# A change to a kernel

A Trainium2 kernel in raw Bass. Each change is traced through the code before it is run; then its result is given, and at the end why.

## The inputs

From the reference program:

~~~python
D_MODEL = 1024
BATCH = 1
SEQ = 512
DEPTH = 2
PLE_DIM = 256
HEAD_DIM = 64
SB_WIDTH = D_MODEL // 4
SB_HEADS = SB_WIDTH // HEAD_DIM
MLA_WIDTH = D_MODEL // 2
MLA_HEADS = MLA_WIDTH // HEAD_DIM
MLA_NOPE_DIM = 64
MLA_ROPE_DIM = 32
MLA_V_DIM = HEAD_DIM
MLA_Q_RANK = 384
MLA_KV_RANK = 256
CONV_WIDTH = D_MODEL // 4
CONV_K = 3
MIX_WIDTH = SB_WIDTH + MLA_WIDTH + CONV_WIDTH
IN_SIZES = (SB_WIDTH, SB_WIDTH, SB_WIDTH,
            MLA_Q_RANK, MLA_KV_RANK, MLA_ROPE_DIM,
            CONV_WIDTH, CONV_WIDTH, CONV_WIDTH)
IN_WIDTH = sum(IN_SIZES)
D_FF = 2816
Q_BLOCK = 128
ROPE_BASE = 10000.0
EPS = 1e-6
NEG_INF = -1e30
N_HEADS_A = 12
N_KV_A = 4
IDX_HEADS = 8
IDX_DIM = 64
IDX_ROPE_DIM = 32
TOPK_MAX = 256
DIL_PATTERNS = ((128, 1), (512, 4), (2048, 16))
HEADS_PER_DIL = 4
N_MEM_HEADS = 4
MEM_TOKENS = 256
D_FF_2 = ((8 * D_MODEL // 3 + 255) // 256) * 256
BLK = 128
ROPE_THETA = 10000.0
NEG = -1e30
A_IN = sum(A_SIZES)
B_IN = sum(B_SIZES)
def setup_inputs(seed=0):
    out = dict(first_inputs(seed))
    for name, value in second_inputs(seed + 1).items():
        if name != "x":
            out[name + "_2"] = value
    return out
def setup_inputs(seed=0):
    import zlib
    import numpy as np
    out = dict(_drawn_inputs(seed))
    spreads = {}
    factors = {'g_mla_q': 6.565,
     'g_mla_kv': 4.512,
     'g_ple_pre': 3.488,
     'l0_norm_mix_2': 7.922,
     'l0_norm_mem_2': 8.0,
     'l0_norm_ffn_2': 7.766,
     'l1_norm_mix_2': 8.0,
     'l1_norm_mem_2': 22.373,
     'l1_norm_ffn_2': 21.551}
    for name, (base, spread) in spreads.items():
        noise = np.random.default_rng([zlib.crc32(name.encode()), seed]).standard_normal(out[name].shape)
        drawn = base * np.exp(spread * noise) if base else spread * noise
        out[name] = __import__('jax').numpy.asarray(drawn.astype(out[name].dtype))
    for name, factor in factors.items():
        out[name] = (out[name] * factor).astype(out[name].dtype)
    return out
~~~

## The kernel

This version passes the check below. Parts that the changes do not touch are left out, as marked.

~~~python
from contextlib import ExitStack, contextmanager
import numpy as np
import concourse.bass as bass
from concourse import mybir
P = 128
D, S, DEPTH = 1024, 512, 2
KD = D // P
QB = S // P
PLE = 256
HD = 64
FF = 2816
KF = FF // P
# ... lines 13 to 64 left out
    def full(self, s, k=1):
        self.items[s.name] = self.items.get(s.name, 0) + k
        return self._value(s) + self.credit.get(s.name, 0)
# ... lines 68 to 86 left out
def program(nc, A, trips):
    ctx = ExitStack()
    at = [-(-nc.sbuf_base // 32) * 32]
# ... lines 90 to 123 left out
    stat = sb("stat", [P, 8, 4])
# ... lines 125 to 128 left out
    raw = [sb(f"raw{j}", [P, TILES * P], offset=o) for j, o in enumerate(slot_at)]
    WL = [sb(f"WL{j}", [P, TILES * P], F32R, offset=o) for j, o in enumerate(slot_at)]
    WH = [sb(f"WH{j}", [P, TILES * P], F32R, offset=o + 4 * KB) for j, o in enumerate(slot_at)]
# ... lines 132 to 146 left out
    VMEM = {"dsa": sb("VMEMa", [P, MB, 4 * HD], offset=ar + 80 * KB), "dil": sb("VMEMb", [P, MB, 4 * HD], offset=ar + 48 * KB)}
    exch = sb("exch", [P, NE], offset=ar + 44 * KB)
    ST = sb("ST", [P, 2, 2, 4 * QB], offset=ar + 44 * KB + 1088)
    XT = sb("XT", [P, 2, 2, 4 * QB], offset=ar + 44 * KB + 1344)
    XD = sb("XD", [P, 2, 2, 4 * QB], offset=ar + 44 * KB + 1600)
    XM = sb("XM", [P, 2, QB, 2 * 4 * QB], offset=ar + 44 * KB + 1856)
    XN = sb("XN", [P, 2, 4 * QB], offset=ar + 44 * KB + 2880)
    XF = sb("XF", [P, 2, 4 * QB], offset=ar + 44 * KB + 3008)
    OH = {"dsa": sb("OHa", [P, KD, S], F32R, offset=ar + 56 * KB), "dil": sb("OHb", [P, KD // 2, S], F32R, offset=ar + 56 * KB), "mla": HH}
    OL = {"dsa": sb("OLa", [P, KD, S], F32R, offset=ar + 16 * KB), "dil": sb("OLb", [P, KD // 2, S], F32R, offset=ar + 64 * KB), "mla": HL}
    OH["mem_dil"], OL["mem_dil"] = OH["dil"], OL["dil"]
    PH = sb("PH", [P, 2, S], F32R, offset=HHo + 12 * KB)
    PL = sb("PL", [P, 2, S], F32R, offset=HLo + 12 * KB)
    PRAW = sb("PRAW", [P, 2, S], offset=HLo + 8 * KB)
    NRAW = sb("NRAW", [P, KD, MEM], offset=Yo)
    PR = sb("PR", [P, 8 * S], offset=Yo)
    PR2 = sb("PR2", [P, 8 * S], offset=HLo)
    PRM = sb("PRM", [P, 8 * MEM], offset=SQo)
    PRT = {"mla": sb("PRTa", [P, 4 * S], offset=SQo)}
    PRT["dsa"] = PRT["dil"] = PRT["mem_dil"] = sb("PRTb", [P, 8 * S], offset=HHo)
    SBE = [sb("SBE0", [P, 2, S], offset=SQo), sb("SBE1", [P, 2, S], offset=ar + 52 * KB)]
    SBL = sb("SBL", [P, 2, 10 * P], offset=Yo)
    SBW = sb("SBW", [P, 2, 10 * P], offset=HHo + 4 * KB)
    POSI = sb("POSI", [P, S], I32, offset=HLo)
    POSF = sb("POSF", [P, S], offset=HLo + 2 * KB)
    ARG = sb("ARG", [P, 2, S], offset=HLo + 4 * KB)
    newF = sb("newF", [P, 2, S], offset=HHo)
    newI = sb("newI", [P, 2, S], offset=HHo + 4 * KB)
    PA, PB, PC, PD = (ctx.enter_context(nc.psum_tensor(f"ps{x}", [P, 2, S], F32)) for x in "ABCD")
    MS_Y, MS_X = PD[:, 0], PD[:, 1]
    credit = {}
    def sem(name, start=0):
        credit[name] = start
        return ctx.enter_context(nc.semaphore(name))
    landed = [sem(f"w_landed{j}") for j in range(RING + 2)]
    w_hi = sem("w_hi")
    w_split = sem("w_split")
    piece_used = sem("piece_used", AHEAD)
    x_in = [sem(f"x_in{k}") for k in range(4)]
    vec_in, cf_in, consts_in = sem("vec_in"), sem("cf_in"), sem("consts_in")
    consts_ok = sem("consts_ok")
    vec_ok = sem("vec_ok")
    dve_step = sem("dve_step")
    act_step = sem("act_step")
    x_ready, x_held = sem("x_ready"), sem("x_held")
    hh_ready, hl_ready = sem("hh_ready"), sem("hl_ready")
    sq_ready, sq_used = sem("sq_ready"), sem("sq_used", 2)
    xs_ready, xsum_ready = sem("xs_ready"), sem("xsum_ready")
    xms_ready = sem("xms_ready")
    rs_ready, ry_ready = sem("rs_ready"), sem("ry_ready")
    ysq_ready, yss_step, out_free = sem("ysq_ready"), sem("yss_step"), sem("out_free", 2)
    ms_ready = sem("ms_ready")
    gs_ready, sg_ready, hf_ready, hidh_ready, hid_ready = map(sem, ("gs_ready", "sg_ready", "hf_ready", "hidh_ready", "hid_ready"))
    gu_free = sem("gu_free")
    yb_ready = sem("yb_ready")
    pj_done = sem("pj_done", 2)
    vt_ready, vt_done = sem("vt_ready"), sem("vt_done", 2)
    z_ready, zl_ready, zsp_ready, e_ready, w_ready = map(sem, ("z_ready", "zl_ready", "zsp_ready", "e_ready", "w_ready"))
    sbo_ready = sem("sbo_ready")
    cv_ready = sem("cv_ready")
    oh_ready, ol_ready = sem("oh_ready"), sem("ol_ready")
    ch_ready, cl_ready = sem("ch_ready"), sem("cl_ready")
    rc_ready = sem("rc_ready")
    mla_done = sem("mla_done")
# ... lines 211 to 216 stand in the diff
    xm_ready, x_got, x_taken, xd_ready, xe_ready = map(sem, ("xm_ready", "x_got", "x_taken", "xd_ready", "xe_ready"))
    p_in, p_ready = sem("p_in"), sem("p_ready")
    em_done = sem("em_done")
    mem_in, late_in = sem("mem_in"), sem("late_in")
    pos_in, tab_saved = sem("pos_in"), sem("tab_saved")
    tab_arg, tab_ok = sem("tab_arg"), sem("tab_ok")
    out_done = sem("out_done")
    saved = {k: nc.dram_tensor(f"table_{k}", (P, 2, S), F32, kind="Internal").ap() for k in "FI"}
    ident, tri, onen = cf[:, C_ID:C_ID + P], cf[:, C_TRI:C_TRI + P], cf[:, C_ONEN:C_ONEN + P]
    W_AT = DEPTH * NV
    w_col = lambda c: VALL[:, W_AT + c:W_AT + c + 1]
    v_col = lambda c: VL[:, c:c + 1]
    C_CONV, C_SQ, C_SK, C_SV, C_CQ, C_KR = 0, 8, 10, 12, 14, 19
    MIX_CHUNKS = [C_CQ + i for i in range(6)] + [C_CONV + i for i in range(6)] + [C_SV, C_SV + 1, C_SQ, C_SK, C_SQ + 1, C_SK + 1]
    SB_V_AT, TURNED_AT = 15, 9
    def mla_rows():
        for c in range(MH // 2):
            for b in range(QB):
                for half in range(2):
                    h, n, cols = 2 * c + half, (b + 1) * P, slice(b * P, (b + 1) * P)
                    r, t = slice(64 * half, 64 * half + 64), slice(32 * (h % 4), 32 * (h % 4) + 32)
                    yield h, None, [(QM[r, c, cols], PROJ[r, c, 0:n], None, 0, 0, n),
                                    (QM[t, 4 + h // 4, cols], PROJ[t, C_KR, 0:n], mb[:, M_CAUSAL:M_CAUSAL + P], b * P, 0, n)], \
                        [VTM[:, j, h * HD:(h + 1) * HD] for j in range(b + 1)], cols
    def dsa_rows():
        for b in range(QB):
            for c in range(6):
                for half in range(2):
                    r = slice(64 * half, 64 * half + 64)
                    kv = 2 * (c // 3) + half
                    n = (b + 1) * P
                    yield 2 * c + half, PROJ[r, c, b * P:(b + 1) * P], \
                        [(PROJ[r, 6 + c // 3, 0:n], SEL[b][:, :], 0, 0, n)], \
                        [VT[:, 0, j, kv * HD:(kv + 1) * HD] for j in range(b + 1)], slice(c % 3 * P, (c % 3 + 1) * P)
    DIL_PAIRS = [(c, b) for c in range(2) for b in range(QB)]
    dil_bank = lambda j, x: (PA, PB)[j % 2][:, x]
    dil_first = lambda b: 0 if b > 0 else P
    dil_stat = lambda c, b, x: (2 * c + x) * QB + b
    dil_part = lambda b, g: slice(dil_first(b), 2 * P) if g == 0 else slice(2 * P, S)
    def dil_probs(j, x):
        i = 2 * j + x
        return (PR, PR2)[i // 8][:, i % 8 * S:(i % 8 + 1) * S]
    def dil_turns(j):
        b = DIL_PAIRS[j][1]
        return [(x, k) for x in range(2) for k in range(0 if b > 0 else 1, 4)]
    def dil_values(c, b, x, k):
        hc = slice((2 * c + x) * HD, (2 * c + x + 1) * HD)
        return (VT[:, 0, b - 1 + k, hc], slice(b * P, (b + 1) * P)) if k < 2 else (VT[:, k - 1, b, hc], slice(b, S, QB))
    dil_turned_at = lambda j, i: (j % 4 * 8 + i) * P
    dil_turn_bank = lambda t: (PC, PA)[t % 4 // 2][:, t % 2]
    def mem_rows(first_q, values):
        for c in range(2):
            for b in range(QB):
                for h in (2 * c, 2 * c + 1):
                    r = slice(64 * (h % 2), 64 * (h % 2) + 64)
                    yield h, PROJ[r, first_q + h // 2, b * P:(b + 1) * P], \
                        [(KVM[r, h // 2, :], None, 0, 0, MEM)], \
                        [values[:, j, h * HD:(h + 1) * HD] for j in range(MB)], slice(b * P, (b + 1) * P)
    CHUNKS = {"dsa": [10, 11, 12, 13, 14, 15] + list(range(10)) + [16, 17], "dil": list(range(IN_DIL))}
    QUERIES = {"dsa": [0, 1, 2, 3, 4, 5, 16, 17], "dil": [0, 1, 6, 7, 12, 13, 18, 19]}
    INDEX, FIRST_STEPS = 8, 9
    SELECTION = [(1, k) for k in range(FIRST_STEPS)]
    SELECTION += [(b, k) for k in range(2 * TOPK // 8) for b in (1, 2) if b == 2 or k >= FIRST_STEPS]
# ... lines 280 to 285 left out
    RAN = {"mla": lambda: list(mla_rows()), "dsa": lambda: list(mem_rows(16, VMEM["dsa"])) + list(dsa_rows()),
# ... lines 287 to 289 left out
    def out_groups(which):
        if which != "dsa":
# ... lines 292 to 305 left out
    START_FILL = {"mla": 2 * S - P, "dsa": 2 * S, "mem_dil": 2 * S}
    def score_bank(which, i):
        return (PA, PB)[i % 4 // 2][:, i % 2]
    def probs(which, i):
        if which == "mem_dil":
            return PRM[:, i % 8 * MEM:(i % 8 + 1) * MEM]
        return PR[:, i % 8 * S:(i % 8 + 1) * S]
# ... lines 313 to 315 left out
        at = pair % turned_slots(which) * 2 * S + block * P
# ... lines 317 to 319 left out
    def row_width(row):
        return max(seg[-2] + seg[-1] for seg in row[2])
# ... lines 322 to 326 left out
    def rope_list(which):
# ... lines 328 to 331 left out
        if which == "dsa":
            return [(PROJ[:, c], P, tabF, C_PFULL) for c in range(8)]
        return [(PROJ[:, 6 * g + c], P, tabF, C_PFULL) for g in range(3) for c in range(4)]
    def v_list(which):
# ... lines 336 to 339 left out
        if which == "dsa":
            return [([PROJ[:, 8 + c, b * P:(b + 1) * P] for b in range(QB)], VT[:, 0, :, c * P:(c + 1) * P]) for c in range(2)]
        if which in ("mem_dsa", "mem_dil"):
# ... lines 343 to 467 left out
    def _(pe):
# ... lines 469 to 536 left out
        def ffn(normed=True, embedding=False):
# ... lines 538 to 560 left out
            with n.loop(2):
                for m in range(4):
                    output_room(normed)
                    for q, tiles in enumerate(DOWN):
# ... lines 565 to 648 left out
        def to_tokens(which):
# ... lines 650 to 653 left out
            for v, tokens in enumerate(v_list(which)):
                to_token(tokens, v)
        def to_token(tokens, v):
            pe.wait_ge(vt_done, n.room(vt_done))
            for b, s in enumerate(tokens[0]):
                t = pe.transpose(PC[:, v % 2, b * P:(b + 1) * P], s, ident)
            t.then_inc(vt_ready, 1)
        def stick_breaking_and_latent_heads():
# ... lines 662 to 709 left out
            def turn_latents(c):
# ... lines 711 to 719 left out
                for b, src in enumerate(v_list("mla")[c][0]):
# ... lines 721 to 744 left out
        def rotate(ropes, first=0):
            for v, (src, rows, tab, perm) in enumerate(ropes):
                pe.wait_ge(rot_done, n.room(rot_done))
                pe.matmul(PC[0:rows, (first + v) % 2], cf[0:rows, perm:perm + rows], src[0:rows], start=True, stop=True).then_inc(rot_ready, 1)
        def dil_scores():
# ... lines 750 to 753 left out
            for j, (c, b) in enumerate(DIL_PAIRS):
# ... lines 755 to 758 left out
                for x, r in enumerate(rows):
                    pe.matmul(dil_bank(j, x)[:, dil_first(b):2 * P], PROJ[r, c, b * P:(b + 1) * P], PROJ[r, 2 + c, near],
                              start=True, stop=False, skip_group_check=True)
                for g in (1, 2):
                    for x, r in enumerate(rows):
# ... lines 764 to 772 left out
            n.full(p_exp, 2 * len(DIL_PAIRS))
        def dil_exchange():
            pe.wait_ge(xm_ready, n.full(xm_ready))
            for layout, at in ((0, E_TO_STEP), (1, E_TO_BLOCK)):
                mm = pe.matmul(MS_X[:, layout * P:(layout + 1) * P], exch[:, at:at + P], XM[:, layout].rearrange("p r n -> p (r n)"),
                               start=layout == 0, stop=layout == 1, skip_group_check=True)
            mm.then_inc(x_got, 1)
        def dil_weigh():
            base, out_base = n.now(pt_done), n.now(ol_ready)
            turns, weighed = 0, 0
            for j in range(len(DIL_PAIRS) + 2):
                if j < len(DIL_PAIRS):
                    blocks = dil_turns(j)
                    pe.wait_ge(p_norm, n.full(p_norm, 2))
                    for g, m in groups(len(blocks)):
                        pe.wait_ge(pt_done, base + max(turns - 3, 0))
                        for i, (x, k) in enumerate(blocks[g:g + m]):
                            t = pe.transpose(dil_turn_bank(turns)[:, i * P:(i + 1) * P], dil_probs(j, x)[:, k * P:(k + 1) * P], ident)
                        t.then_inc(pt_ready, 1)
                        turns += 1
                if j >= 2:
                    c, b = DIL_PAIRS[j - 2]
                    blocks = dil_turns(j - 2)
                    if j == 2:
                        pe.wait_ge(ol_ready, out_base)
                    weighed += len(groups(len(blocks)))
                    pe.wait_ge(pt_done, base + weighed)
                    for i in sorted(range(len(blocks)), key=lambda i: (blocks[i][1], blocks[i][0])):
                        x, k = blocks[i]
                        v, cols = dil_values(c, b, x, k)
                        at = dil_turned_at(j - 2, i)
                        mm = pe.matmul(PD[64 * x:64 * x + 64, c, cols], v, PRT["dil"][:, at:at + P], start=b == 0 and k == 1,
                                       stop=b == QB - 1 and k == 3, skip_group_check=True)
                    mm.then_inc(pv_done, 1)
            n.room(pt_done, turns)
            n.full(ol_ready, 2)
        def attend(which):
            pairs = pairs_of(which)
            ahead, late = ahead_of(which)
            pe.wait_ge(rot_done, n.now(rot_done))
            pe.wait_ge(vt_done, n.now(vt_done))
            exp_base, out_base, turned_base = n.now(p_exp), n.now(ol_ready), n.now(pt_done)
            turns, weighed, group = 0, 0, 0
            ends = [g[0] for g in out_groups(which)]
            def scores(j):
                if j == ahead and which in START_FILL:
                    keep_clock(PC[:, 0], START_FILL[which])
                if j >= ahead or which == "mem_dil":
                    pe.wait_ge(p_exp, exp_base + 2 * (j - ahead) + 2)
                if which == "dsa" and j >= MEM_PAIRS and (j - MEM_PAIRS) % 6 == 0:
                    pe.wait_ge(sel_ready, n.full(sel_ready))
                last = len(pairs[j][0][2]) - 1
                for s in range(last + 1):
                    for x, (h, q, segs, values, cols) in enumerate(pairs[j]):
                        qa, key, mask, at_mask, at_key, w = (q, *segs[s]) if q is not None else segs[s]
                        mm = pe.matmul(score_bank(which, 2 * j + x)[:, at_key:at_key + w], qa, key, start=s == 0,
                                       stop=s == last and mask is None, skip_group_check=True)
                for x, (h, q, segs, values, cols) in enumerate(pairs[j]):
                    for seg in segs:
                        mask, at_mask = seg[-4], seg[-3]
                        if mask is not None:
                            mm = pe.matmul(score_bank(which, 2 * j + x)[:, at_mask:at_mask + mask.shape[-1]], identb[:], mask,
                                           start=False, stop=True, skip_group_check=True)
                mm.then_inc(s_ready, 1)
            def turn_pair(j):
                nonlocal turns
                pe.wait_ge(p_norm, n.full(p_norm, 2))
                blocks = [probs(which, 2 * j + x)[:, b * P:(b + 1) * P] for x in range(2) for b in range(len(pairs[j][x][3]))]
                for g, m in groups(len(blocks)):
                    pe.wait_ge(pt_done, n.room(pt_done))
                    for b in range(m):
                        t = pe.transpose(PC[:, turns % 2, b * P:(b + 1) * P], blocks[g + b], ident)
                    t.then_inc(pt_ready, 1)
                    turns += 1
            def weigh(j):
                nonlocal weighed, group
                if j == 0:
                    pe.wait_ge(ol_ready, out_base)
                elif j in ends:
                    group += 1
                    if group >= 2:
                        pe.wait_ge(ol_ready, out_base + group - 1)
                weighed += len(groups(pair_blocks(pairs[j])))
                pe.wait_ge(pt_done, turned_base + weighed)
                blocks = len(pairs[j][0][3])
                for b in range(blocks):
                    for x, (h, q, segs, values, cols) in enumerate(pairs[j]):
                        o = PD[64 * x:64 * x + 64, group % 2, cols]
                        mm = pe.matmul(o, values[b], turned(which, j, x * blocks + b), start=b == 0, stop=b == blocks - 1,
                                       skip_group_check=True)
                mm.then_inc(pv_done, 1)
            for j in range(len(pairs) + late + 1):
                if j < len(pairs):
                    scores(j)
                if which == "mem_dil" and j == 1:
                    dil_exchange()
                if which == "mem_dil" and j == 6:
                    pe.wait_ge(x_taken, n.full(x_taken))
                if 0 <= j - late < len(pairs):
                    turn_pair(j - late)
                if j - late - 1 >= 0:
                    weigh(j - late - 1)
            n.full(p_exp, 2 * len(pairs))
            n.full(ol_ready, len(ends))
        def out_projection(which, normed=True):
            pe.wait_ge(ol_ready, n.now(ol_ready))
            pe.wait_ge(pt_done, n.now(pt_done))
            with n.loop(KD // 4):
                for j in range(4):
                    output_room(normed)
                    pe.wait_ge(w_split, n.full(w_split))
                    piece(next_slot(), PC[:, j % 2], OH[which], OL[which], KD)
            if normed:
                mean_square_y()
        def memory_squares(step):
            squares(KD, MEM, out=MS_Y, some=(2 * step, 2 * step + 1))
        def next_piece(p, between=()):
            pe.wait_ge(pj_done, n.room(pj_done))
            pe.wait_ge(w_split, n.full(w_split))
            slot, at = next_slot(), 0
            for stop, then in (*between, (KD, None)):
                if stop > at:
                    piece(slot, PA[:, p % 2], HH[:, at:], HL[:, at:], stop - at, at == 0, stop == KD, first_tile=at,
                          done=piece_used if stop == KD else None)
                at = stop
                if then is not None:
                    then()
        def project_dsa():
            used = n.now(lr_used)
            def logits(i):
                pe.wait_ge(lr_used, n.room(lr_used, 2))
                for i in (i, i + 1):
                    b, h = LOGITS[i]
# ... lines 906 to 914 left out
            def rotate_chunk(c):
                src, rows, tab, perm = rope_list("dsa")[c]
# ... lines 917 to 986 left out
        for kind in ("dsa", "dil"):
            if kind == "dsa":
# ... lines 989 to 991 left out
                to_tokens("dsa")
                attend("dsa")
# ... lines 994 to 999 left out
            if kind == "dsa":
                out_projection("dsa", False)
# ... lines 1002 to 1013 left out
    def _(act):
# ... lines 1015 to 1030 left out
        def rstd(src, out, size, ready, extra=0.0, w=S):
            act.activation(out[:, 0:w], src[:, 0:w], ACT.Ln, scale=-1.0 / size, bias=epsc[:, 0:1]).then_inc(act_step, 1)
            act.wait_ge(act_step, n.full(act_step))
            act.activation(out[:, 0:w], out[:, 0:w], ACT.Exp, scale=-0.5, bias=0.0 if not extra else lnsc[:, 0:1]).then_inc(ready, 1)
        def embed(m):
            done = piece_used if m % 4 == 3 else part_done
            act.wait_ge(done, n.full(done))
            act.activation(PROJ[:, m], em_bank(m), ACT.Copy).then_inc(em_done, 1)
        def pre_norm(gain, embedding=False):
            for k in range(KD):
                act.wait_ge(x_ready, n.full(x_ready))
                if gain is not None:
                    act.activation(HH[:, k], X[:, k], ACT.Copy, scale=gain(k)).then_inc(hh_ready, 1)
# ... lines 1044 to 1048 left out
        def input_norm(gain):
            for k in range(KD):
# ... lines 1051 to 1054 left out
                act.activation(x_bank(k), X[:, k], ACT.Copy).then_inc(x_held, 1)
                act.activation(HH[:, k], X[:, k], ACT.Copy, scale=gain(k)).then_inc(hh_ready, 1)
# ... lines 1057 to 1068 left out
        def squares(chunks, bank, size, out, extra=0.0, w=S):
            for k, c in enumerate(chunks):
# ... lines 1071 to 1074 left out
        def ffn(normed=True, layer=None):
            tables_for(ACT.Silu)
            with n.loop(KF // 2) as i:
                for j in range(2):
# ... lines 1079 to 1082 left out
                    act.activation(HIDH[:, bass.ds(2 * i + j, 1)].rearrange("p a n -> p (a n)"), US[:, j], ACT.Copy).then_inc(hidh_ready, 1)
# ... lines 1084 to 1086 left out
            if layer is not None:
# ... lines 1088 to 1090 left out
                act.activation(PH[:], PRAW[:], ACT.Copy).then_inc(p_ready, 1)
# ... lines 1092 to 1101 left out
        def outputs(pieces, tabs=()):
            if tabs:
                tables_for(ACT.Sin)
            for m in range(KD):
# ... lines 1106 to 1109 left out
                act.activation(Y[:, m], PC[:, m % 2], ACT.Copy).then_inc(out_free, 1)
# ... lines 1111 to 1121 left out
        def to_tokens(which):
            for v, tokens in enumerate(v_list(which)):
                to_token(tokens, v)
        def to_token(tokens, v):
# ... lines 1126 to 1128 left out
            act.activation(dst, bank, ACT.Copy).then_inc(vt_done, 1)
        def dil_exponentials():
            tokens = v_list("mem_dil") + v_list("dil")
            for j, (c, b) in enumerate(DIL_PAIRS):
# ... lines 1133 to 1144 left out
        def dil_weigh():
            used_base, turns = n.now(pv_done), 0
            for j in range(len(DIL_PAIRS) + 2):
                if j < len(DIL_PAIRS):
                    if j >= 4:
                        act.wait_ge(pv_done, used_base + j - 3)
                    for g, m in groups(len(dil_turns(j))):
                        at = dil_turned_at(j, g)
                        act.wait_ge(pt_ready, n.full(pt_ready))
                        act.activation(PRT["dil"][:, at:at + m * P], dil_turn_bank(turns)[:, 0:m * P], ACT.Copy).then_inc(pt_done, 1)
                        turns += 1
                if j >= 2 and (j - 1) % 4 == 0:
                    c = (j - 2) // 4
                    act.wait_ge(pv_done, used_base + j - 1)
                    act.activation(OH["dil"][:, c], PD[:, c], ACT.Copy).then_inc(oh_ready, 1)
            n.full(pv_done, len(DIL_PAIRS))
        def stick_breaking():
            def log1p(i):
                e = sb_exp(i)
                act.wait_ge(z_ready, n.full(z_ready))
                act.activation(e, sb_bank(i), ACT.Abs).then_inc(act_step, 1)
                act.wait_ge(act_step, n.full(act_step))
                act.activation(e, e, ACT.Exp, scale=-1.0).then_inc(act_step, 1)
                act.wait_ge(act_step, n.full(act_step))
                act.activation(e, e, ACT.Ln, bias=1.0).then_inc(zl_ready, 1)
            def weight(i):
                act.wait_ge(e_ready, n.full(e_ready))
                if i == 2 * QB:
                    act.wait_ge(sbo_ready, n.full(sbo_ready))
                act.activation(SBW[:, i % 2, sb_part(i)], sb_bank(i), ACT.Exp).then_inc(w_ready, 1)
            act.wait_ge(pj_done, n.now(pj_done) - 2)
            for u in range(len(SB_PAIRS) + 1):
                units, older = ((2 * u, 2 * u + 1) if u < len(SB_PAIRS) else (), (2 * u - 2, 2 * u - 1) if u > 0 else ())
                for i in units:
                    log1p(i)
                for i in older:
                    weight(i)
                if u % 2 == 0 and u < MH:
                    act.wait_ge(vt_ready, n.full(vt_ready))
                    act.activation(v_list("mla")[u // 2][1], latent_value_bank(u // 2).rearrange("p (b c) -> p b c", c=P),
                                   ACT.Copy).then_inc(vt_done, 1)
            act.wait_ge(sbo_ready, n.full(sbo_ready))
            for c in range(2):
                act.activation(HH[:, c], PD[:, c], ACT.Copy).then_inc(oh_ready, 1)
            for c in range(2):
                act.wait_ge(cv_ready, n.full(cv_ready))
                act.activation(HH[:, 6 + c], T[:, c], ACT.Copy).then_inc(oh_ready, 1)
        def attend(which):
            pairs = pairs_of(which)
            ahead, late = ahead_of(which)
            used_base, turns = n.now(pv_done), 0
            def exponentials(j):
                for x, row in enumerate(pairs[j]):
                    i, w = 2 * j + x, row_width(row)
                    if x == 0:
                        act.wait_ge(nm_ready, n.full(nm_ready, 2))
                    act.activation(probs(which, i)[:, 0:w], score_bank(which, i)[:, 0:w], ACT.Exp, bias=stat[:, i % 8, 0:1],
                                   accum_out=stat[:, i % 8, 1:2]).then_inc(p_exp, 1)
            def copy_turned(j):
                nonlocal turns
                slots = turned_slots(which)
                if j >= slots:
                    act.wait_ge(pv_done, used_base + j - slots + 1)
                for g, m in groups(pair_blocks(pairs[j])):
                    at = j % slots * 2 * S + g * P
# ... lines 1210 to 1220 stand in the diff
                if group is not None:
                    act.wait_ge(pv_done, used_base + j - late)
                    out, bank = heads_out(OH, PD[:, group % 2], which, group)
                    act.activation(out, bank, ACT.Copy).then_inc(oh_ready, 1)
            n.full(pv_done, len(pairs))
        act.wait_ge(vec_in, 16)
        act.wait_ge(consts_ok, 1)
        input_norm(lambda k: w_col(W_FIRST + k))
        with n.loop(DEPTH) as layer:
            act.wait_ge(vec_ok, n.full(vec_ok))
            ffn()
            residual(lambda k: v_col(V_PRE_MIX + k))
            n.full(piece_used, IN_A)
            act.wait_ge(pj_done, n.full(pj_done, 6))
            squares([PROJ[:, C_CQ + c] for c in range(KQ)], MS_Y, QR, RY, extra=1.0)
            squares([PROJ[:, C_CQ + KQ + c] for c in range(KKV)], MS_X, KVR, YSS)
            for c in range(KQ + KKV):
                act.activation(CH[:, c], PROJ[:, C_CQ + c], ACT.Copy, scale=v_col(V_MQ + c)).then_inc(ch_ready, 1)
            to_tokens("sb")
            n.full(pj_done, IN_A - 6)
            stick_breaking()
            n.full(piece_used, MH)
            attend("mla")
            outputs(1)
            residual(lambda k: v_col(V_PRE2 + k))
            ffn(layer=layer)
            residual(lambda k: v_col(V_PRE_PLE + k), embedding=True)
            n.full(piece_used, KD)
            tables_for(ACT.Sigmoid)
            for m in range(KD + 1):
                if m < KD:
                    act.wait_ge(pj_done, n.full(pj_done))
                    act.nop(nofuse=True)
                    act.activation(ple_bank(m), ple_bank(m), ACT.Sigmoid).then_inc(sg_ready, 1)
                if m > 0:
                    act.wait_ge(yb_ready, n.full(yb_ready))
                    if 2 < m < KD:
                        act.wait_ge(yss_step, n.full(yss_step))
                    act.nop(nofuse=True)
                    act.activation(gate_square(m - 1), Y[:, m - 1], ACT.Square).then_inc(ysq_ready, 1)
            n.full(yss_step)
            tables_for(LOG_EXP)
            residual(lambda k: v_col(V_NEXT + k))
        for kind in ("dsa", "dil"):
            pieces = IN_DSA if kind == "dsa" else IN_DIL
            n.full(piece_used, pieces + 4)
            n.full(pj_done, pieces + 4)
            load(NRAW[:], A["mem"], mem_in)
            load(tabF[:], saved["F"], late_in)
            load(*((tabI[:], saved["I"]) if kind == "dsa" else (exch[:], A["exch"])), late_in)
            act.wait_ge(mem_in, n.full(mem_in, 16))
            squares([NRAW[:, k] for k in range(KD)], MS_Y, D, YSS, w=MEM)
            def memory_high(k):
                gain = w_col((W_MEM0 if kind == "dsa" else W_MEM1) + k)
                if kind == "dsa":
                    act.activation(NRAW[:, k], NRAW[:, k], ACT.Copy, scale=gain).then_inc(act_step, 1)
                    act.wait_ge(act_step, n.full(act_step))
                    act.activation(NH[:, k], NRAW[:, k], ACT.Copy).then_inc(ch_ready, 1)
                else:
                    act.activation(NH[:, k], NRAW[:, k], ACT.Copy, scale=gain).then_inc(ch_ready, 1)
            if kind == "dsa":
                act.wait_ge(vt_ready, n.full(vt_ready))
                act.activation(WIT[:], index_weight_bank.rearrange("p (b c) -> p b c", c=P)[:, :, 0:IDXH],
                               ACT.Copy, scale=float(IDXH ** -0.5 * HD ** -0.5)).then_inc(vt_done, 1)
                for i, (b, h) in enumerate(LOGITS):
# ... lines 1286 to 1293 left out
            if kind == "dsa":
                to_tokens("mem_dsa")
                to_tokens("dsa")
                attend("dsa")
# ... lines 1298 to 1301 left out
            n.full(piece_used, KD if kind == "dsa" else KD // 2)
            pre_norm(lambda k: w_col((W_FFN0 if kind == "dsa" else W_FFN1) + k))
            ffn(False)
            pre_norm((lambda k: w_col(W_MIX1 + k)) if kind == "dsa" else None)
    @block.vector
    def _(dve):
# ... lines 1308 to 1313 left out
        def step(ins):
            ins.then_inc(dve_step, 1)
            dve.wait_ge(dve_step, n.full(dve_step))
# ... lines 1317 to 1336 left out
        def sum_squares():
            dve.wait_ge(xs_ready, n.full(xs_ready, KD))
            step(dve.tensor_tensor(Y[:, 0:4], Y[:, 0:4], Y[:, 4:8], ALU.add))
            step(dve.tensor_tensor(Y[:, 0:2], Y[:, 0:2], Y[:, 2:4], ALU.add))
            dve.tensor_tensor(Y[:, 0], Y[:, 0], Y[:, 1], ALU.add).then_inc(xsum_ready, 1)
        def plain_residual(per, gain):
            def sum_square(k):
# ... lines 1344 to 1348 left out
                ins = dve.tensor_tensor(Y[:, 0], Y[:, 0], Y[:, k], ALU.add)
# ... lines 1350 to 1372 left out
        def ffn(normed=True, embedding=False):
# ... lines 1374 to 1395 left out
            if normed:
# ... lines 1397 to 1399 left out
                step(dve.tensor_copy(POSF[:], POSI[:]))
# ... lines 1401 to 1428 left out
        def stick_breaking_and_latent_heads():
# ... lines 1430 to 1435 left out
            def latent_pieces(m):
# ... lines 1437 to 1440 left out
                if m % 2 == 1:
                    dve.tensor_tensor(QM[:, c], PC[:, 0], RY[:], ALU.mult)
                    ins = dve.tensor_tensor(PROJ[:, c], PC[:, 1], YSS[:], ALU.mult)
                else:
                    if c < 2:
                        dve.tensor_tensor(QM[:, 4 + c], PC[:, 1], RY[:], ALU.mult)
                    ins = dve.tensor_tensor(PROJ[:, C_SV + c], PC[:, 0], YSS[:], ALU.mult)
                ins.then_inc(mla_done, 1)
                n.full(mla_done)
            e_base = n.now(e_ready)
            for u in range(len(SB_PAIRS)):
                if u < 2:
                    softplus(2 * u)
                latent_pieces(u)
                if u >= 2:
                    softplus(2 * u)
                softplus(2 * u + 1)
                if u in (0, 2):
                    turn([(QM[:, 4 + u // 2], P, tabM, C_PMLA)], PD[:, 1])
            n.full(e_ready, len(SB_UNITS))
            for c in range(2):
                low_of(PD[:, c], c)
            for c in range(2):
                low_of(T[:, c], 6 + c)
        def low_of(src, c, which="mla"):
            dve.wait_ge(oh_ready, n.full(oh_ready))
            dve.tensor_tensor(OL[which][:, c], src, OH[which][:, c], ALU.subtract).then_inc(ol_ready, 1)
        def convolution_step(c, k):
            b, g, h = PROJ[:, C_CONV + c], PROJ[:, C_CONV + 2 + c], PROJ[:, C_CONV + 4 + c]
            y = T[:, c]
            tap = lambda k: v_col(V_CONV + 2 * k + c)
            if k > 0:
                dve.wait_ge(dve_step, n.now(dve_step))
            if k == 0:
                ins = dve.tensor_tensor(g, g, h, ALU.mult)
            elif k == 1:
                ins = dve.tensor_scalar(y, g, tap(2), None, ALU.mult)
            elif k == 2:
                ins = dve.scalar_tensor_tensor(out=y[:, 1:], in0=g[:, :S - 1], scalar=tap(1), in1=y[:, 1:], op0=ALU.mult, op1=ALU.add)
            elif k == 3:
                ins = dve.scalar_tensor_tensor(out=y[:, 2:], in0=g[:, :S - 2], scalar=tap(0), in1=y[:, 2:], op0=ALU.mult, op1=ALU.add)
            else:
                dve.tensor_tensor(y, y, b, ALU.mult).then_inc(cv_ready, 1)
                return
            ins.then_inc(dve_step, 1)
            n.full(dve_step)
        def turn(ropes, bank=None, first=0):
            for v, (src, rows, tab, perm) in enumerate(ropes):
                dve.wait_ge(rot_ready, n.full(rot_ready))
                got = (PC[:, (first + v) % 2] if bank is None else bank)[0:rows]
                dve.tensor_tensor(got, got, tab[0:rows, 1], ALU.mult).then_inc(dve_step, 1)
                n.full(dve_step)
                step(dve.tensor_tensor(src[0:rows], src[0:rows], tab[0:rows, 0], ALU.mult))
                dve.tensor_tensor(src[0:rows], src[0:rows], got, ALU.add).then_inc(rot_done, 1)
                n.full(rot_done)
        def latent_low(c):
            dve.wait_ge(ch_ready, n.full(ch_ready))
            dve.scalar_tensor_tensor(out=CL[:, c], in0=PROJ[:, C_CQ + c], scalar=v_col(V_MQ + c), in1=CH[:, c],
                                     op0=ALU.mult, op1=ALU.subtract).then_inc(cl_ready, 1)
        def attend(which, steps=None):
            pairs = pairs_of(which)
            ahead, late = ahead_of(which)
            def peak(j):
                at = 2 * j % 8
                w = row_width(pairs[j][0])
                dve.wait_ge(s_ready, n.full(s_ready))
                dve.tensor_reduce(stat[:, at:at + 2, 0:1], (PA, PB)[j % 2][:, :, 0:w], AX.X, ALU.max,
                                  negate=True).then_inc(nm_ready, 2)
# ... lines 1509 to 1516 stand in the diff
                if which == "mem_dil" and j in (1, 2, 4):
                    (dil_spread, dil_gather, dil_factors)[(1, 2, 4).index(j)]()
                if j < len(pairs):
                    peak(j)
                if steps is not None:
                    selection_steps(steps(j))
                if 0 < j <= len(pairs):
                    normalize(j - 1)
                group = ended_group(which, j - late)
                if group is not None:
                    dve.wait_ge(oh_ready, n.full(oh_ready))
                    low, bank = heads_out(OL, PD[:, group % 2], which, group)
                    high, bank = heads_out(OH, PD[:, group % 2], which, group)
                    dve.tensor_tensor(low, bank, high, ALU.subtract).then_inc(ol_ready, 1)
        def dil_peaks():
            for j, (c, b) in enumerate(DIL_PAIRS):
                both = ST[:, :, 0].rearrange("p g (h b) -> p h g b", b=QB)[:, 2 * c:2 * c + 2, :, b:b + 1]
                banks = (PA, PB)[j % 2][:, :, :].rearrange("p x (g n) -> p x g n", g=2)
                dve.wait_ge(s_ready, n.full(s_ready))
                if b > 0:
                    dve.tensor_reduce(both, banks, AX.X, ALU.max, negate=True).then_inc(nm_ready, 1)
                else:
                    dve.tensor_reduce(both[:, :, 0], banks[:, :, 0, P:2 * P], AX.X, ALU.max, negate=True)
                    dve.tensor_reduce(both[:, :, 1], banks[:, :, 1], AX.X, ALU.max, negate=True).then_inc(nm_ready, 1)
        def dil_spread():
            dve.wait_ge(p_exp, n.full(p_exp, 2 * len(DIL_PAIRS)))
            for layout, col in ((0, E_STEP), (1, E_BLOCK)):
                for i in range(QB):
                    ins = dve.tensor_scalar(XM[:, layout, i], ST[:, layout].rearrange("p k n -> p (k n)"), exch[:, col + i:col + i + 1],
                                            None, ALU.mult)
            ins.then_inc(xm_ready, 1)
        def dil_gather():
            dve.wait_ge(x_got, n.full(x_got))
            for layout, src, col in ((1, MS_X[:, 0:P], E_BLOCK), (0, MS_X[:, P:2 * P], E_STEP)):
                got = src.rearrange("p (a k h n) -> p a k h n", a=QB, k=2, h=4)
                out = XT[:, layout].rearrange("p k (h a) -> p a k h", a=QB)
                for i in range(QB):
                    one = exch[:, col + i:col + i + 1]
                    if i == 0:
                        ins = dve.tensor_scalar(out, got[:, :, :, :, i], one, None, ALU.mult)
                    else:
                        ins = dve.scalar_tensor_tensor(out=out, in0=got[:, :, :, :, i], scalar=one, in1=out, op0=ALU.mult, op1=ALU.add)
                    step(ins)
            dve.sem_inc(x_taken, 1)
            step(dve.tensor_tensor(XN[:], ST[:, :, 0], XT[:, :, 0], ALU.min))
            dve.tensor_tensor(XD[:, 0], XN[:], ST[:, :, 0], ALU.subtract)
            dve.tensor_tensor(XD[:, 1], XN[:], XT[:, :, 0], ALU.subtract).then_inc(xd_ready, 1)
        def dil_factors():
            dve.wait_ge(xe_ready, n.full(xe_ready))
            step(dve.tensor_tensor(XN[:], XD[:, 0], ST[:, :, 1], ALU.mult))
            step(dve.tensor_tensor(XF[:], XD[:, 1], XT[:, :, 1], ALU.mult))
            step(dve.tensor_tensor(XN[:], XN[:], XF[:], ALU.add))
            step(dve.reciprocal(XN[:], XN[:]))
            step(dve.tensor_tensor(XF[:], XD[:, 0], XN[:], ALU.mult))
        def dil_normalize():
            for j, (c, b) in enumerate(DIL_PAIRS):
                for x in range(2):
                    at = dil_stat(c, b, x)
                    for g in range(2):
                        p = dil_probs(j, x)[:, dil_part(b, g)]
                        ins = dve.tensor_scalar(p, p, XF[:, g, at:at + 1], None, ALU.mult)
                    ins.then_inc(p_norm, 1)
            for c in range(2):
                low_of(PD[:, c], c, "dil")
        def take(kind, p):
            m = CHUNKS[kind][p]
            dve.wait_ge(piece_used, n.full(piece_used))
            dve.scalar_tensor_tensor(out=PROJ[:, m], in0=mix_bank(p) if kind == "dsa" or p < 2 else PA[:, p % 2],
# ... lines 1585 to 1587 left out
        def memory_low(kind, some=range(KD)):
            for k in some:
                dve.wait_ge(ch_ready, n.full(ch_ready))
                dve.scalar_tensor_tensor(out=NL[:, k], in0=NRAW[:, k], scalar=w_col((W_MEM0 if kind == "dsa" else W_MEM1) + k),
# ... lines 1592 to 1598 left out
        def logit(i):
# ... lines 1600 to 1605 left out
            else:
                ins = dve.scalar_tensor_tensor(out=score[b][:], in0=got, scalar=WIT[:, b, h:h + 1],
# ... lines 1608 to 1610 left out
            if h == 0:
# ... lines 1612 to 1614 left out
                step(dve.tensor_tensor(d, d, MASKED, ALU.add))
# ... lines 1616 to 1631 left out
        def angle(inv, tab, t):
            x, y = ARG[:, 0], ARG[:, 1]
            quarter, shift = ((0.25, np.pi / 2), (0.0, 0.0))[t]
            step(dve.tensor_scalar(x, POSF[:], w_col(W_INV + inv), None, ALU.mult))
            step(dve.tensor_scalar(y, x, 1.0 / TWO_PI, quarter, ALU.mult, ALU.add))
            step(dve.tensor_scalar(y, y, ROUND, None, ALU.add))
            step(dve.tensor_scalar(y, y, ROUND, None, ALU.subtract))
            for part in (PI_A, PI_B, PI_C):
                step(dve.scalar_tensor_tensor(out=x, in0=y, scalar=-part, in1=x, op0=ALU.mult, op1=ALU.add))
            step(dve.tensor_scalar(x, x, float(shift), 3.14159250, ALU.add, ALU.min))
# ... lines 1642 to 1699 left out
        for kind in ("dsa", "dil"):
            dve.wait_ge(rs_ready, n.full(rs_ready))
            if kind == "dsa":
# ... lines 1703 to 1716 left out
                ropes = rope_list("dsa")
# ... lines 1718 to 1737 left out
                attend("dsa", lambda j: 2 if j < 12 else 1)
# ... lines 1739 to 1763 left out
            plain_residual((1, 1) if kind == "dsa" else (0, 1), lambda k: w_col((W_FFN0 if kind == "dsa" else W_FFN1) + k))
            ffn(False)
            plain_residual((3, 3), (lambda k: w_col(W_MIX1 + k)) if kind == "dsa" else None)
# ... lines 1767 to 1770 left out
def constants():
# ... lines 1772 to 1777 left out
    for col, (c, starts, half) in enumerate(((C_PMLA, (0, 32, 64, 96), ROPE // 2), (C_PFULL, (0, 64), HD // 2), (C_PIDX, (0, 64), 16))):
# ... lines 1779 to 1800 left out
    at = 0
# ... lines 1802 to 1908 left out
~~~

## The check

Each version is built for the chip and then run in the instruction-level simulator with its race detector on. The run must end, and the outputs must be finite and agree with the reference within bounds. A version can fail by a data race, a semaphore race, a deadlock, NaN or inf, wrong values, a read of memory that it has not written, or a refusal by the build. The simulator fills memory that was never written with NaN and refuses most reads of bytes that still belong to an earlier tile.

## Change 1, to the kernel above

~~~diff
--- before.py
+++ after.py
@@ -211,6 +211,7 @@
     rot_ready, rot_done = sem("rot_ready"), sem("rot_done", 2)
     s_ready, nm_ready, p_exp, p_norm, pt_ready, pv_done = map(sem, ("s_ready", "nm_ready", "p_exp", "p_norm", "pt_ready", "pv_done"))
     pt_done = sem("pt_done", 2)
+    inv_ready = sem("inv_ready")
     part_done = sem("part_done")
     lg_ready, lr_ready, lr_used = sem("lg_ready"), sem("lr_ready"), sem("lr_used", 4)
     sel_ready, mask_ready = sem("sel_ready"), sem("mask_ready")
@@ -1210,11 +1211,20 @@
                     act.wait_ge(pt_ready, n.full(pt_ready))
                     act.activation(PRT[which][:, at:at + m * P], PC[:, turns % 2, 0:m * P], ACT.Copy).then_inc(pt_done, 1)
                     turns += 1
+            def normalize_odd(j):
+                i, w = 2 * j + 1, row_width(pairs[j][1])
+                p = probs(which, i)[:, 0:w]
+                act.wait_ge(inv_ready, n.full(inv_ready))
+                act.activation(p, p, ACT.Copy, scale=stat[:, i % 8, 2:3]).then_inc(p_norm, 1)
+            if which != "dsa":
+                n.full(inv_ready, len(pairs))
             for j in range(len(pairs) + late + 1):
                 if which == "mem_dil" and j == 3:
                     dil_exchange()
                 if j < len(pairs):
                     exponentials(j)
+                if which == "dsa" and 0 < j <= len(pairs):
+                    normalize_odd(j - 1)
                 if 0 <= j - late < len(pairs):
                     copy_turned(j - late)
                 group = ended_group(which, j - late)
@@ -1509,8 +1519,9 @@
             def normalize(j):
                 at = 2 * j % 8
                 dve.wait_ge(p_exp, n.full(p_exp, 2))
-                step(dve.reciprocal(stat[:, at:at + 2, 2:3], stat[:, at:at + 2, 1:2]))
-                for x, row in enumerate(pairs[j]):
+                dve.reciprocal(stat[:, at:at + 2, 2:3], stat[:, at:at + 2, 1:2]).then_inc(inv_ready, 1)
+                dve.wait_ge(inv_ready, n.full(inv_ready))
+                for x, row in enumerate(pairs[j][:1] if which == "dsa" else pairs[j]):
                     p = probs(which, 2 * j + x)[:, 0:row_width(row)]
                     dve.tensor_scalar(p, p, stat[:, at + x, 2:3], None, ALU.mult).then_inc(p_norm, 1)
             for j in range(len(pairs) + late + 1):
~~~

### Trace

1. Hunks in order, without judgement.
 - Hunk 1 adds the semaphore `inv_ready`, starting at 0 with no credit.
 - Hunk 2, on the Scalar engine in `attend`, adds `normalize_odd(j)`. It waits on `inv_ready`, rewrites `probs(which, 2j+1)` in SBUF with scale `stat[:, (2j+1)%8, 2:3]`, and increments `p_norm` by 1. It is called for "dsa" only, after `exponentials(j)` and before `copy_turned(j - late)`. For other kinds, `n.full(inv_ready, len(pairs))` moves the count only.
 - Hunk 3, on the Vector engine in `normalize`, moves the reciprocal from `dve_step` to `inv_ready`. For "dsa" it keeps only row x=0 (`pairs[j][:1]`), so this engine gives `p_norm` +1 per pair instead of +2.

2. Is `inv_ready` counted alike on both engines? The Vector engine does one increment and one `n.full(inv_ready)` per pair, for every kind. The Scalar engine counts `len(pairs)` up front for "mla" and "mem_dil", and one per pair for "dsa". `normalize_odd(j - 1)` runs for j = 1 to len(pairs), which gives len(pairs) waits. The "mla" call stands inside the DEPTH loop, and both sides advance by len(pairs) per trip. The loop range reaches j = len(pairs), because it ends at len(pairs)+late. The counts agree.

3. Are the new operands legal? `probs` for "dsa" is `PR[:, i % 8 * S : ...]`, an F32 SBUF buffer, and `stat[:, i % 8, 2:3]` is a [128,1] SBUF column. An ACTIVATE takes a per-partition pointer scale by the Trainium skill's page on ScalarE activation LUTs. No PSUM bank is touched. The width is that of row 2j+1, as for its exponentials. This closes.

4. Who writes the scale before it is read? Pair 0, row 1: the Vector engine writes `stat[:, 0:2, 2:3]` in the reciprocal, whose completion gives `inv_ready` = base+1. The Scalar engine waits for base+1 and then reads `stat[:, 1, 2:3]`. The reciprocal itself follows `dve.wait_ge(p_exp, n.full(p_exp, 2))`, so both exponentials of pair 0 and their accumulator outputs have completed. The Scalar engine's own read of the `p` it wrote is thereby ordered through `p_exp`, reciprocal and `inv_ready`. This matters because the Trainium skill's page on VectorE perf modes warns that a same-engine read after write needs a semaphore, a ScalarE accumulator output included. The chain supplies one.

5. Is the Vector engine's own read of the reciprocal ordered? `dve.wait_ge(inv_ready, n.full(inv_ready))` replaces the wait inside `step`. Only this engine increments `inv_ready`, and it increments once per pair, so the value base+j+1 can only mean reciprocal j. It closes.

6. Does the new wait close a cycle? Scalar trip j=1 runs exponentials(1), then waits for reciprocal 0. Vector trip 1 runs `peak(1)`, selection steps, then `normalize(0)`, which needs `p_exp` from exponentials(0), already issued. `peak(1)` needs scores(1) from the Tensor engine, which exponentials(1) needs as well. Vector trip j-1 may wait for `oh_ready`, which the Scalar engine gives in its own trip j-1, earlier than `normalize_odd(j-1)` in trip j. The bodies of `selection_steps` and `ahead_of` are left out; nothing printed makes them wait on the new instruction. No cycle is visible.

7. Reuse of the eight slots: the pair j+4 shares `stat` columns and `PR` slots with pair j. Reciprocal j+4 waits for exponentials(j+4), which stand behind `normalize_odd(j)` on the Scalar queue, strict FIFO by the skill. Its scale is therefore read before the column is rewritten. This also closes.

8. The remaining new item is `p_norm`, now fed by two engines in "dsa". Call D_j the Vector increment for row 2j and A_j the Scalar increment for row 2j+1. The consumer in `turn_pair(j)` is `pe.wait_ge(p_norm, n.full(p_norm, 2))`, so with base N it waits for N+2, N+4, N+6 and so on. The intended meaning of N+2 is D_0 and A_0. Can another pair of increments give N+2?

9. First trips by hand. The Scalar queue is exp(0), exp(1), A_0, copies if any, exp(2), A_1, and onward. The Vector queue is peak(0), peak(1), reciprocal 0, D_0, peak(2), selection steps, reciprocal 1, D_1. D_1 needs `p_exp` = base+4, which exp(1) gives, and exp(1) stands before A_0. D_1 needs its own reciprocal and nothing from A_0. peak(2) needs scores(2), which needs at most `p_exp` of earlier pairs, again not A_0. With 1 ≤ `late`, or any value, no `p_norm` wait stands between scores(2) and D_1 except `turn_pair` waits in the Tensor queue.

10. That last sentence needs testing, since a Tensor wait might hold D_1 back. The Tensor queue at trip j is scores(j), turn_pair(j-late), weigh(j-late-1). If `late` is 2 or more, scores(2) precedes turn_pair(0), and D_1 is free of A_0. If `late` were 1, turn_pair(0) would come in trip 1 and its wait for N+2 would precede scores(2). peak(2) precedes normalize(1) on the Vector queue, so D_1 would then follow that wait and the wait would be safe. `ahead_of` is left out, so the value of `late` is not visible. The Vector engine's `normalize` lags the scores by one, and `turned_slots` with eight probability slots suggests a lag of at least 2, though this is not proven.

11. A check at `late` = 2, middle trip j = 10. turn_pair(8) waits for N+18. Vector trip 10 gives D_9 after `p_exp` counts exp(9). The Scalar engine has exp(9) in trip 9 ahead of A_8. So D_0..D_9 (10) plus A_0..A_7 (8) make 18 with A_8 missing. The Tensor engine may transpose `probs("dsa", 17)`, slot 1, while the Scalar engine is still scaling it. Neither engine's FIFO orders D_9 against A_8. At the last pair L-1 no D_L exists, so the wait for N+2L is exact, but an earlier wait such as this one is ambiguous.

12. Consequence: one wait can be met by {D_0..D_j, A_0..A_(j-1), D_(j+1)} instead of the intended set. The root is a semaphore with two unordered producers. The unordered read of the odd row of `PR` by the transpose against the Scalar write is the data race that follows from it. Values would be wrong only if the Vector engine overtakes in time. "mla" and "mem_dil" keep both increments on the Vector engine and stay sound.

13. Weighing: counts, operands, scale ordering and slot reuse close. The fault is `p_norm` incremented from two engines that can be one pair apart, independent of the timing actually met, provided `late` exceeds 1. The forecast is a semaphore race at the "dsa" `turn_pair` wait, with a report as a data race on `PR` second. A pass remains possible if `late` is 1.

Verdict before the run: it fails with a semaphore race (chance of passing: 17 in 100).

### Result

The version failed with a semaphore race.

~~~text
SemaphoreRace: DVE (I-14818) increments semaphore 163:p_norm from 66 to 67 and is not ordered after PE (I-6880)'s wait for it >= 66, which can be met by Activation (I-11866) (incremented it to 66) and also by this update: on hardware the wait may pass after either.
~~~

## Trying a fix

Step 9 found it: from 64 after "mla", D_0 and A_0 give 66; I-14818 is D_1 (66 to 67), unordered after I-6880's wait, and I-11866 is A_0. Each producer needs its own semaphore, which keeps the odd rows on the Scalar engine.

~~~diff
--- before.py
+++ after.py
@@ -212,5 +212,5 @@
     s_ready, nm_ready, p_exp, p_norm, pt_ready, pv_done = map(sem, ("s_ready", "nm_ready", "p_exp", "p_norm", "pt_ready", "pv_done"))
     pt_done = sem("pt_done", 2)
-    inv_ready = sem("inv_ready")
+    inv_ready, p_odd = sem("inv_ready"), sem("p_odd")
     part_done = sem("part_done")
     lg_ready, lr_ready, lr_used = sem("lg_ready"), sem("lr_ready"), sem("lr_used", 4)
@@ -838,5 +838,7 @@
             def turn_pair(j):
                 nonlocal turns
-                pe.wait_ge(p_norm, n.full(p_norm, 2))
+                pe.wait_ge(p_norm, n.full(p_norm, 1 if which == "dsa" else 2))
+                if which == "dsa":
+                    pe.wait_ge(p_odd, n.full(p_odd))
                 blocks = [probs(which, 2 * j + x)[:, b * P:(b + 1) * P] for x in range(2) for b in range(len(pairs[j][x][3]))]
                 for g, m in groups(len(blocks)):
@@ -1216,5 +1218,5 @@
                 p = probs(which, i)[:, 0:w]
                 act.wait_ge(inv_ready, n.full(inv_ready))
-                act.activation(p, p, ACT.Copy, scale=stat[:, i % 8, 2:3]).then_inc(p_norm, 1)
+                act.activation(p, p, ACT.Copy, scale=stat[:, i % 8, 2:3]).then_inc(p_odd, 1)
             if which != "dsa":
                 n.full(inv_ready, len(pairs))
~~~

In "dsa", `p_norm` now counts only even rows from the Vector engine and `p_odd` only odd rows from the Scalar engine, so each wait names one producer in queue order. Both count len(pairs) on each side, and "mla", "mem_dil" and `dil_weigh` keep two per pair. The remaining risks are a fault that the first one hid, such as a cycle through the left-out selection code, and the count of semaphores; both look small. Chance of passing: 88 in 100.

The patched version passed the check.

The run confirms that the split cures the fault in the simulator; the patched version was not run on a chip. The overlap and the odd rows on the Scalar engine stay, at the price of one more semaphore. The start value of 64 is likely, since the loop accounting is left out. "Each producer needs its own semaphore" is too strong: ordering D_(j+1) after A_j would also do. No other printed place shows the slip.

## Why change 1 failed

The rule behind the message: a wait must not be meetable by an update that is ordered neither after it nor after the increments it counts. Before the change both increments of a pair came from the Vector queue, so each value of `p_norm` had one meaning. A chip could be harmed: the engines run independently and synchronize only through semaphores (the Trainium skill's architecture page), so the transpose could read the odd row of `PR` before or during its scaling. That interleaving was not run.

The trace in hindsight. The forecast was right, and steps 8 and 9 decided it. Step 11 recounts correctly: 10 Vector plus 8 Scalar increments make 18, and row 17 uses slot 1. Steps 10, 11 and 13 rested on the left-out `ahead_of`. Step 10's view that a `late` of 1 would make the first wait safe holds, because that wait would then precede scores(2) and so D_1; if the reported wait is the first "dsa" pair's, the failure thus points to a `late` of at least 2. Step 13 is false in making the fault depend on a `late` above 1 and in leaving a pass possible at 1: with L pairs, no peak(L) stands before normalize(L-1). D_(L-1) then needs only exponentials(L-1), whose scores precede turn_pair(L-2) and which stand before A_(L-2) on the Scalar queue, so it could meet that wait in place of A_(L-2). Step 6 left `selection_steps` unseen; the patched version keeps the same `inv_ready` wait and ran to its end, which settles that doubt. The second report on `PR` named in step 13 did not appear; the patched version orders that access by `p_odd`.

To carry over. When part of a loop's work moves to another engine, check every semaphore that both engines now increment: if one can run a pair ahead of the other, a wait on their sum no longer says which items are done. Give each producer its own semaphore and wait, or order the one's next increment after the other's.
